# A change to a kernel

A Trainium2 kernel in raw Bass. Each change is traced through the code before it is run; then its result is given, and at the end why.

## The inputs

From the reference program:

~~~python
D_MODEL = 1024
BATCH = 1
SEQ = 1024
DEPTH = 1
DEC_BATCH = 1
DEC_SEQ = 256
PAST_LEN = 128
D_MIX = D_MODEL
HEAD_DIM = 64
D_ATTN = D_MIX // 2
N_HEADS = D_ATTN // HEAD_DIM
N_KV_HEADS = 2
Q_PER_KV = N_HEADS // N_KV_HEADS
D_KV = N_KV_HEADS * HEAD_DIM
D_CONV = D_MIX - D_ATTN
CONV_WIDTH = 31
CONV_PAD = CONV_WIDTH // 2
D_IN = D_ATTN + 2 * D_KV + 2 * D_CONV
N_EXPERTS = 16
CAPACITY_FACTOR = 2
D_EXPERT = D_MODEL
GRID_W = 64
ROPE_THETA = 10000.0
ROPE_AXIS_DIM = HEAD_DIM // 2
Q_BLOCK = 128
EPS = 1e-6
kernel_name = "hybrid_conformer_axialgqa_ec_moe_encoder"
_drawn_inputs = setup_inputs
def setup_inputs(seed: int = 0) -> dict:
    key = jax.random.key(seed)
    ks = jax.random.split(key, 24)
    f32 = jnp.float32
    nrm = lambda k, shape, sc: jax.random.normal(k, shape, f32) * sc
    D = D_MODEL
    return {
        "x_prompt": nrm(ks[0], (BATCH, SEQ, D), 1.0),
        "x_sample": nrm(ks[1], (DEC_BATCH, DEC_SEQ, D), 1.0),
        "c_prompt": nrm(ks[2], (BATCH, D), 1.0),
        "c_sample": nrm(ks[3], (DEC_BATCH, D), 1.0),
        "ada_w": nrm(ks[4], (DEPTH, D, 6 * D), 0.5 * D ** -0.5),
        "ada_b": nrm(ks[5], (DEPTH, 6 * D), 0.02),
        "norm_mix": 1.0 + nrm(ks[6], (DEPTH, D), 0.05),
        "w_in": nrm(ks[7], (DEPTH, D, D_IN), D ** -0.5),
        "q_norm": 1.0 + nrm(ks[8], (DEPTH, HEAD_DIM), 0.05),
        "k_norm": 1.0 + nrm(ks[9], (DEPTH, HEAD_DIM), 0.05),
        "conv_w": nrm(ks[10], (DEPTH, CONV_WIDTH, 1, D_CONV), CONV_WIDTH ** -0.5),
        "conv_b": nrm(ks[11], (DEPTH, D_CONV), 0.02),
        "conv_ln_g": 1.0 + nrm(ks[12], (DEPTH, D_CONV), 0.05),
        "conv_ln_b": nrm(ks[13], (DEPTH, D_CONV), 0.02),
        "w_out": nrm(ks[14], (DEPTH, D_MIX, D), D_MIX ** -0.5),
        "norm_ffn": 1.0 + nrm(ks[15], (DEPTH, D), 0.05),
        "w_router": nrm(ks[16], (DEPTH, D, N_EXPERTS), D ** -0.5),
        "w_gate": nrm(ks[17], (DEPTH, N_EXPERTS, D, D_EXPERT), D ** -0.5),
        "w_up": nrm(ks[18], (DEPTH, N_EXPERTS, D, D_EXPERT), D ** -0.5),
        "w_down": nrm(ks[19], (DEPTH, N_EXPERTS, D_EXPERT, D), D_EXPERT ** -0.5),
    }
def setup_inputs(seed=0):
    import zlib
    import numpy as np
    out = dict(_drawn_inputs(seed))
    spreads = {}
    factors = {'ada_b': 3.94,
     'norm_mix': 6.786,
     'q_norm': 8.0,
     'k_norm': 8.0,
     'conv_b': 8.0,
     'conv_ln_g': 7.046,
     'conv_ln_b': 8.0,
     'norm_ffn': 5.212}
    for name, (base, spread) in spreads.items():
        noise = np.random.default_rng([zlib.crc32(name.encode()), seed]).standard_normal(out[name].shape)
        drawn = base * np.exp(spread * noise) if base else spread * noise
        out[name] = __import__('jax').numpy.asarray(drawn.astype(out[name].dtype))
    for name, factor in factors.items():
        out[name] = (out[name] * factor).astype(out[name].dtype)
    return out
~~~

## The kernel

This version passes the check below. Parts that the changes do not touch are left out, as marked.

~~~python
from contextlib import ExitStack
import numpy as np
import concourse.bass as bass
from concourse import mybir
F32 = mybir.dt.float32
F32R = mybir.dt.float32r
U32 = mybir.dt.uint32
ACT = mybir.ActivationFunctionType
ALU = mybir.AluOpType
AX = mybir.AxisListType
P = 128
D = 1024
KC = D // P
SP_TOK, SS_TOK = 1024, 256
TOK = SP_TOK + SS_TOK
NT = TOK // P
NPAIR = NT // 2
HD = 64
NH = 8
NKV = 2
QPK = NH // NKV
DA = NH * HD
DKV = NKV * HD
DC = D - DA
CC = DC // P
TAPS = 31
# ... lines 27 to 42 left out
PROMPT_TILES = SP_TOK // P
SHIFT1, SCALE1, GATE1, SHIFT2, SCALE2, GATE2 = (i * KC for i in range(6))
ADA_BLOCK = 512
STRIP = 32
ADA_SETS = ((SHIFT1, 4), (GATE1, 4), (SCALE2, 4))
ROW_C, ROW_NMIX, ROW_NFFN, ROW_CB, ROW_LG, ROW_LB, ROW_AB = 0, 16, 24, 32, 36, 40, 44
ROWS = ROW_AB + 48
def encoder_layer(nc, x_p, x_s, c_p, c_s, ada_w, ada_b, norm_mix, w_in, q_norm, k_norm, conv_w, conv_b,
# ... lines 51 to 56 left out
    Z1 = small + 16384
    Z2 = Z1 + 81920
    Z3 = Z2 + 93184
    at = {"small": small}
    def put(name, shape, dt, offset):
        return nc.alloc_sbuf_tensor_at(name, shape, dt, offset=offset)
# ... lines 63 to 68 left out
    ident = keep("ident", [P, P])
# ... lines 70 to 82 left out
    negmax = keep("negmax", [P, 4])
# ... lines 84 to 103 left out
    taps_row = put("taps_row", [TAPS, DC], F32, Z3 + 512)
    gains = put("gains", [P, 2, HD], F32, Z3 + 2560)
    ngains = put("ngains", [P, 2, HD], F32, Z3 + 3072)
    cos_sb = put("cos_sb", [P, 8, HD // 2], F32, Z3 + 4096)
    sin_sb = put("sin_sb", [P, 8, HD // 2], F32, Z3 + 5120)
# ... lines 109 to 115 stand in the diff
    sq = put("sq", [P, 10, HD], F32, Z3 + 15360)
    rot1 = sq
    rot2 = put("rot2", [P, 10, HD], F32, Z3 + 17920)
    sig = put("sig", [P, 2, 2 * P], F32, Z2 + 4096 * (SP_TOK // P - 2))
    ada2_at = [Z1, Z1 + 8192] + [Z1 + 32768 + 8192 * i for i in range(KC - 2)]
    ada2 = [put(f"ada2_{k}", [P, 4 * ADA_BLOCK], F32, ada2_at[k]) for k in range(KC)]
    c_at = (Z3, Z3 + 4096, Z3 + 10240)
    c_t = [put(f"c_t{i}", [P, CC, n], F32, c_at[i]) for i, (_, n) in enumerate(SPANS)]
    w_out_sb = put("w_out_sb", [P, KC, D], F32, Z1)
# ... lines 125 to 133 stand in the diff
    x_again = put("x_again", [P, 2, D], F32, Z1 + 32768)
    x1 = put("x1", [P, 2, D], F32, Z1 + 40960)
    xn2 = put("xn2", [P, 2, D], F32, Z1 + 49152)
    h2_t = put("h2_t", [P, KC, 2 * P], F32, Z2 + 65536)
    w_hi = put("w_hi", [P, KC, D], F32R, Z2)
# ... lines 139 to 161 left out
    STREAM = NPH * KC
    RING = STREAM // 2
# ... lines 164 to 173 left out
    gate2_p = put("gate2_p", [P, D], F32, Z3 + 16384)
# ... lines 175 to 183 left out
    gate2_s = put("gate2_s", [P, D // 4], F32, at["small"])
    bias_rows = put("bias_rows", [8, D // 4], F32, at["small"] + 8192)
    assert at["small"] + 8192 + D <= Z1
    with ExitStack() as ctx:
        two = [ctx.enter_context(nc.psum_tensor(f"banks{2 * i}", [P, 2, 512], F32)) for i in range(4)]
        def bank(k):
            return two[k // 2][:, k % 2, :]
        def sem(name):
            return ctx.enter_context(nc.semaphore(name))
# ... lines 193 to 201 left out
        fills_made = sem("fills_made")
# ... lines 203 to 207 left out
        rows_ready = sem("rows_ready")
# ... lines 209 to 219 left out
        t_free = [sem(f"t_free{i}") for i in range(2)]
# ... lines 221 to 233 left out
        high_ready = sem("high_ready")
        bias_rows_loaded = sem("bias_rows_loaded")
# ... lines 236 to 242 stand in the diff
        turned = sem("turned")
# ... lines 244 to 252 stand in the diff
        var_ready = sem("var_ready")
        root_ready = sem("root_ready")
# ... lines 255 to 263 left out
        mix_gated = sem("mix_gated")
# ... lines 265 to 306 left out
        chunk_used = sem("chunk_used")
# ... lines 308 to 321 left out
        gate2_made = sem("gate2_made")
        gate2_ready = sem("gate2_ready")
        strip_no_made = sem("strip_no_made")
        pe_steps = sem("pe_steps")
        act_steps = sem("act_steps")
        pool_steps = sem("pool_steps")
        turn_at = {}
        n_turns = [0]
# ... lines 330 to 343 left out
        def pair(p):
            return (p + NPAIR - 1) % NPAIR
        def tile(q):
            return 2 * pair(q // 2) + q % 2
# ... lines 348 to 352 left out
        def attention_phases():
            n = 0
            for t0, nt in ((0, SP_TOK // P), (SP_TOK // P, SS_TOK // P)):
                for j in range(NKV):
                    yield j, t0, nt, n
                    n += nt
# ... lines 359 to 376 stand in the diff
            o = P * (q - (PROMPT_TILES, 0, FIRST // P)[s])
            return t_mix[:, :, P * q:P * (q + 1)], t_c[s][:, :, o:o + P]
        block = ctx.enter_context(nc.Block())
        @block.sync
        def _(sp):
            for r, src, n in ((ROW_C, c_p[0], KC), (ROW_C + KC, c_s[0], KC), (ROW_NMIX, norm_mix[0], KC),
                              (ROW_NFFN, norm_ffn[0], KC), (ROW_CB, conv_b[0], CC), (ROW_LG, ln_g[0], CC),
                              (ROW_LB, ln_b[0], CC), (ROW_AB, ada_b[0], 6 * KC)):
                sp.dma_start(rows[r:r + n, :], src.rearrange("(k q) -> k q", q=P)).then_inc(rows_loaded, 16)
            sp.dma_start(taps_row[:, :], conv_w[0, :, 0, :]).then_inc(rows_loaded, 16)
# ... lines 387 to 427 left out
            def load_gate_up(e, h, before=None):
                for i in range(KC // 2):
                    if before is not None:
                        sp.wait_ge(chunk_used, before + KC * h + 2 * i + 2)
                    pair = slice(2 * i, 2 * i + 2)
                    sp.dma_start(raw[h][:, pair, 0:D // 2], gate_view[e, h, :, pair, :]).then_inc(raw_loaded[2 * h + i // 2], 16)
                    sp.dma_start(raw[h][:, pair, D // 2:D], up_view[e, h, :, pair, :]).then_inc(raw_loaded[2 * h + i // 2], 16)
            def load_down(e, before=None):
                for i in range(KC // 2):
                    if before is not None:
                        sp.wait_ge(chunk_used, before + 2 * KC + 2 * i + 2)
                    pair = slice(2 * i, 2 * i + 2)
                    sp.dma_start(raw[2][:, pair, :], down_view[e, :, pair, :]).then_inc(raw_loaded[4 + i // 2], 16)
# ... lines 441 to 447 stand in the diff
                if p == NPAIR - 1:
                    sp.wait_ge(mix_ready, NT)
                    load_gate_up(0, 0)
                for a in range(2):
# ... lines 452 to 454 left out
                    sp.wait_ge(x1_ready, q + 1)
                    sp.dma_start(dst_y[P * a:P * (a + 1), :], x1[:, a, :]).then_inc(y_stored[a], 16)
                    sp.wait_ge(xn2_ready, q + 1)
                    sp.dma_start(dst_n[P * a:P * (a + 1), :], xn2[:, a, :]).then_inc(xn_stored[a], 16)
# ... lines 459 to 466 left out
        def _(pool):
# ... lines 468 to 474 left out
            pool.memset(a_t[:, :, 0:A_PROMPT], 0.0).then_inc(fills_made, 1)
            pool.memset(a_t[:, :, A_PROMPT + SP_TOK:A_SAMPLE], 0.0).then_inc(fills_made, 1)
            pool.memset(a_t[:, :, A_SAMPLE + SS_TOK:A_ROW], 0.0).then_inc(fills_made, 1)
            pool.wait_ge(fills_made, 5)
            for j in range(4):
                if j:
                    pool.wait_ge(strip_no_made, j)
                pool.memset(strip_no[STRIP * j:STRIP * (j + 1), :], float(j)).then_inc(strip_no_made, 1)
            pool.wait_ge(strip_no_made, 4)
            pool.memset(flip[:, :], 0.0).then_inc(flip_made, 1)
# ... lines 485 to 491 stand in the diff
                if q:
                    pool.wait_ge(rotated, q)
                pool.tensor_tensor(sq[:, :, :], qk[a][:, :, :], qk[a][:, :, :], ALU.mult).then_inc(sq_ready, 1)
# ... lines 495 to 498 left out
                for b in range(2):
                    for g, h0, nh in ((0, 0, NH), (1, NH, NKV)):
# ... lines 501 to 528 stand in the diff
            for q in range(NT):
                p, a = q // 2, q % 2
                pool.wait_ge(x_reloaded, 16 * (p + 1))
                pool.wait_ge(mix_gated, q + 1)
                pool.tensor_tensor(x1[:, a, :], x1[:, a, :], x_again[:, a, :], ALU.add).then_inc(x1_ready, 1)
            def fetch(e, n):
                pool.tensor_copy(i_now[:, 0:1], i_top_p[:, bass.ds(e, 1)]).then_inc(idx_copied, 1)
                pool.tensor_copy(i_now[0:CAP_S, 1:2], i_top_s[0:CAP_S, bass.ds(e, 1)]).then_inc(idx_copied, 1)
                pool.wait_ge(idx_copied, n)
                pool.sem_inc(pool_steps, 1)
# ... lines 539 to 545 stand in the diff
            pool.sem_inc(ye_free, 1)
            fetch(0, 2)
            y_s_strips = y_s[0].rearrange("t (j c) -> (t j) c", j=4)
            def expert(e, more):
# ... lines 550 to 553 left out
                pool.tensor_copy(i_now[:, 2:3], i_top_p[:, bass.ds(e, 1)]).then_inc(idx_copied, 1)
                pool.tensor_copy(i_now[:, 3:4], i_row_s[:, bass.ds(e, 1)]).then_inc(idx_copied, 1)
# ... lines 556 to 570 left out
        def _(act):
# ... lines 572 to 592 left out
            def x_out(p, i):
                n = turn_at["x", p] + i
                act.wait_ge(t_ready[n % 2], n // 2 + 1)
                for c in range(2):
                    k = 2 * i + c
                    last = act.activation(h_t[:, (p + 1) % 2, k, :], bank(n % 2)[:, 256 * c:256 * (c + 1)], ACT.Identity,
                                          scale=a1[:, k, group(pair(p)):group(pair(p)) + 1],
                                          bias=mod[:, SHIFT1 + k, group(pair(p)):group(pair(p)) + 1])
# ... lines 601 to 613 left out
            def copies(p, a):
# ... lines 615 to 618 left out
                act.wait_ge(qkv_ready, 2 * q + 1)
# ... lines 620 to 626 stand in the diff
            def sigmoid(p, i):
                n = CC * p + i
                act.wait_ge(u_ready, n + 1)
# ... lines 630 to 636 stand in the diff
            x_out(0, 2)
# ... lines 638 to 662 left out
            def squares(s):
                for c in range(CC):
                    act.wait_ge(centred, CC * s + c + 1)
                    act.activation(sq_c[s][:, c, :], c_t[s][:, c, :], ACT.Square).then_inc(squared, 1)
# ... lines 667 to 671 left out
            def silu_span(s):
                for c in range(CC):
                    act.wait_ge(scaled, CC * s + c + 1)
                    act.activation(c_t[s][:, c, :], c_t[s][:, c, :], ACT.Silu, scale=cols[:, ROW_LG + c:ROW_LG + c + 1],
                                   bias=cols[:, ROW_LB + c:ROW_LB + c + 1]).then_inc(conv_out, 1)
            def gate_row_out(n):
                act.wait_ge(gate_rows_ready, n + 1)
                act.activation(gate1_row[:, n // 2, 512 * (n % 2):512 * (n % 2) + 512], bank(4 + n % 2), ACT.Copy).then_inc(gate_rows_copied, 1)
# ... lines 680 to 686 left out
            copy_rows(2)
# ... lines 688 to 751 stand in the diff
                a = q % 2
# ... lines 753 to 758 left out
                act.activation(xn2[:, a, :], x1[:, a, :], ACT.Square, accum_out=ss_x[:, 0:1]).then_inc(x1_squared, 1)
                act.wait_ge(x1_squared, q + 1)
                act.activation(rt_x[:, 0:1], ss_x[:, 0:1], ACT.Sqrt, scale=1.0 / D, bias=eps_col[:, :]).then_inc(x1_root, 1)
            def h2_out(p):
                if p:
                    act.wait_ge(logits_ready, p)
                for i in range(0, 4, 2):
                    n = 4 * p + i
                    act.wait_ge(t2_ready[n % 2], n // 2 + 1)
                    for c in range(2):
                        k = 2 * i + c
                        last = act.activation(h2_t[:, k, :], bank(4 + n % 2)[:, 256 * c:256 * (c + 1)], ACT.Identity,
                                              scale=a2[:, k, group(p):group(p) + 1],
                                              bias=mod[:, SHIFT2 + k, group(p):group(p) + 1])
# ... lines 773 to 787 left out
                act.activation(v, v, ACT.Exp).then_inc(router_exp, 1)
# ... lines 789 to 797 stand in the diff
            def split_high(e, c):
                ph, k = c // KC, c % KC
                act.wait_ge(raw_loaded[c // 4], (32 if ph == 2 else 64) * (e + 1))
                act.wait_ge(chunk_used, STREAM * e + c + 1)
                act.activation(high[c % RING][:, :], raw[ph][:, k, :], ACT.Copy).then_inc(hi_ready, 1)
# ... lines 803 to 805 left out
            def silu_rows(e, h):
                act.wait_ge(chunk_used, RING + STREAM * e + KC * (h + 1))
# ... lines 808 to 820 left out
            def x_high(e, h):
                act.wait_ge(x_scaled, 2 * e + h + 1)
                act.activation(x_hi[:, 4 * h:4 * h + 4, :], x_full[:, 4 * h:4 * h + 4, :], ACT.Copy).then_inc(x_hi_ready, 1)
            act.wait_ge(mix_ready, NT)
            for c in range(5):
                split_high(0, c)
            for a in range(2):
                act.wait_ge(xn_stored[a], 16 * NPAIR)
# ... lines 829 to 834 stand in the diff
            x_high(0, 1)
# ... lines 836 to 869 left out
        def _(pe):
# ... lines 871 to 987 left out
            def mod_row(out, row, bias_row, c, n):
                m = out.shape[0]
                pe.matmul(out, ident[:, row:row + 1].to_broadcast([P, m]), mod_rows[:, c:c + n], start=True, stop=False)
                for i in range(n // 256):
                    last = pe.matmul(out[:, 256 * i:256 * (i + 1)], ident[0:8, bias_row + i:bias_row + i + 1].to_broadcast([8, m]),
                                     bias_rows[:, :], start=False, stop=(i == n // 256 - 1))
                return last
# ... lines 995 to 1020 left out
            for n in (last_turn - 1, last_turn):
# ... lines 1022 to 1036 stand in the diff
                pe.wait_ge(probs_ready, n + 1)
                kk = nk // 2
                for half in range(2):
                    pe.wait_ge(turn_bank_free, 2 * n + half + 1)
                    for k in range(kk):
# ... lines 1042 to 1099 stand in the diff
                    pe.wait_ge(mix_gated, q - 1)
                attn, conv = tile_parts(mix_lo, c_lo, q)
# ... lines 1102 to 1121 left out
            def route(p):
# ... lines 1123 to 1126 left out
                for k in range(KC):
                    last = pe.matmul(bank(6)[0:NE, 0:2 * P], router[:, k, :], h2_t[:, k, :], start=(k == 0), stop=(k == KC - 1))
# ... lines 1129 to 1135 stand in the diff
                project_out(2 * p, 1)
                if p:
# ... lines 1138 to 1154 left out
            for i in range(HT):
                last = pe.transpose(bank(4)[0:RANKED, P * i:P * (i + 1)], aff_h[:, i, :, :].rearrange("p h e -> p (h e)"), ident[:, :])
            last.then_inc(aff_turned, 1)
# ... lines 1158 to 1169 stand in the diff
            turn_logits(NPAIR - 1, NPAIR)
            pe.wait_ge(aff_ready, 2)
            for t in range(SP_TOK // P, NT):
# ... lines 1173 to 1178 stand in the diff
            for i in range(2):
                last = pe.transpose(bank(0)[:, 2 * RANKED + NE * i:2 * RANKED + NE * (i + 1)],
                                    top_s4[:, i, :, :].rearrange("e j q -> e (j q)"), ident[0:NE, 0:NE])
# ... lines 1182 to 1244 left out
            def expert(e, more):
# ... lines 1246 to 1279 left out
                    strips(e + 1, 0)
                for k in range(4, KC):
# ... lines 1282 to 1288 stand in the diff
            strips(0, 0)
            with pe.Fori(0, NE - 1) as e:
# ... lines 1291 to 1293 left out
        def _(dve):
            dve.wait_ge(cols_turned, 1)
            dve.tensor_copy(cols[:, :], bank(0)[:, 0:ROWS]).then_inc(cols_ready, 1)
            dve.tensor_copy(taps[:, :, :], bank(0)[:, 128:128 + CC * TAPS].rearrange("p (c t) -> p c t", c=CC)).then_inc(cols_ready, 1)
            dve.wait_ge(gains_loaded, 64)
            dve.tensor_scalar(gains[:, 0, :], gains[:, 0, :], HD ** -0.5, None, ALU.mult).then_inc(gains_scaled, 1)
# ... lines 1300 to 1322 left out
            def mod_cols(s, turned=7):
                c0, nb = ADA_SETS[s]
                for j in range(nb):
                    c = c0 + 4 * j
                    bias = cols[:, ROW_AB + c:ROW_AB + c + 4].unsqueeze(2).to_broadcast([P, 4, 2])
# ... lines 1328 to 1382 left out
            def tap(s, c, k):
                o, n = SPANS[s]
                if isinstance(k, int) and k == 0:
                    dve.tensor_scalar(c_t[s][:, c, :], a_t[:, c, o:o + n], taps[:, c, 0:1], cols[:, ROW_CB + c:ROW_CB + c + 1],
                                      ALU.mult, ALU.add).then_inc(conv_done[s], 1)
                else:
                    dve.wait_ge(conv_done[s], k * CC + (c + 1 - CC))
                    dve.scalar_tensor_tensor(out=c_t[s][:, c, :], in0=a_t[:, c, bass.ds(k + o, n)], scalar=taps[:, c, bass.ds(k, 1)],
                                             in1=c_t[s][:, c, :], op0=ALU.mult, op1=ALU.add).then_inc(conv_done[s], 1)
            def some_taps(s, first, last):
                for i in range(first, last):
                    tap(s, i % CC, i // CC)
            BESIDE = 40
            S_TAPS, A_TAPS = ((0, 0), (0, 70), (70, 124), (124, 124), (124, 124)), ((0, 0), (0, 0), (0, 12), (12, 68), (68, 124))
            def beside(p, first, last):
                if p:
                    todo = [(0, i) for i in range(*S_TAPS[p])] + [(1, i) for i in range(*A_TAPS[p])]
                    n = len(todo)
                    for s, i in todo[n * first // BESIDE:n * last // BESIDE]:
                        tap(s, i % CC, i // CC)
            x_out(0, 1)
            x_out(0, 3)
            for p in range(NPAIR):
# ... lines 1406 to 1412 stand in the diff
                    low_out(p - 1, 0, 0)
                    low_out(p - 1, 0, 1)
# ... lines 1415 to 1458 left out
            AHEAD = 7
# ... lines 1460 to 1472 left out
            def maximum(n, h, nk):
                dve.wait_ge(scores_ready, n + 1)
                dve.tensor_reduce(negmax[:, h:h + 1], two[h % 2][:, :, :].rearrange("p b n -> p (b n)")[:, 0:P * nk], AX.X,
                                  ALU.max, negate=True).then_inc(max_ready, 1)
# ... lines 1477 to 1479 left out
            def tile_low(q):
                dve.wait_ge(s_hi_ready, q + 1)
                attn, conv = tile_parts(mix_t, c_t, q)
# ... lines 1483 to 1550 stand in the diff
                a = q % 2
# ... lines 1552 to 1556 left out
                dve.tensor_tensor(x1[:, a, :], two[a][:, :, :].rearrange("p b n -> p (b n)"), gate1_row[:, g, :], ALU.mult).then_inc(mix_gated, 1)
# ... lines 1558 to 1753 left out
def rope_tables():
    pos = np.arange(SP_TOK)
    inv = (10000.0 ** (-np.arange(0, HD // 2, 2, dtype=np.float32) / np.float32(HD // 2))).astype(np.float32)
# ... lines 1757 to 1777 left out
~~~

## The check

Each version is built for the chip and then run in the instruction-level simulator with its race detector on. The run must end, and the outputs must be finite and agree with the reference within bounds. A version can fail by a data race, a semaphore race, a deadlock, NaN or inf, wrong values, a read of memory that it has not written, or a refusal by the build. The simulator fills memory that was never written with NaN and refuses most reads of bytes that still belong to an earlier tile. The race detector takes semaphore waits and drains, with what follows from them, as order. Queue order serves between TensorE's matmuls and transposes, except in the row-tile case below; on another engine it does not order a compute instruction's write after an earlier compute instruction's read, whatever the distance. It also counts as data races, when nothing orders them, two engines on one PSUM bank and 32-partition quadrant, reads included; two matmuls from different row tiles of one tiling mode into one bank and quadrant; and two Pool instructions in which different Q7 cores both read or both write the same 16 partitions, the cores being counted from each operand's start partition. A wait on an engine's compute instruction covers its earlier compute instructions. Most reads of SBUF or PSUM bytes last written under another tensor's name are refused, padding included.

## Change 1, to the kernel above

~~~diff
--- before.py
+++ after.py
@@ -109,7 +109,7 @@
     q_st = put("q_st", [P, NT, NH, P], F32R, Z2)
     k_hi = put("k_hi", [P, NKV, TOK], F32R, Z2 + 40960)
     k_lo = put("k_lo", [P, NKV, TOK], F32R, Z2 + 51200)
-    v_one = put("v_one", [P, NT, NKV, HD + 1], F32, Z2 + 61440)
+    v_rows = put("v_rows", [P, NT, NKV, HD], F32, Z2 + 61440)
     a_t = put("a_t", [P, CC, A_ROW], F32, Z2 + 71680)
     junk = put("junk", [P, 2, 2, D], F32, Z1 + 8192)
     qk = [put(f"qk{i}", [P, 10, HD], F32, Z3 + 10240 + 2560 * i) for i in range(2)]
@@ -125,9 +125,10 @@
     probs = put("probs", [P, 2, SP_TOK], F32, Z1 + 32768)
     probs_t = put("probs_t", [P, KC, QPK, P], F32, Z1 + 40960)
     mix_t = put("mix_t", [P, CC, TOK], F32, Z1 + 57344)
-    q_now = put("q_now", [P, 2, P], F32R, Z1 + 77824)
-    out_rows = put("out_rows", [P, QPK, HD], F32, Z1 + 78848)
-    rsum = put("rsum", [P, QPK, 1], F32, Z1 + 79872)
+    inv_rows = put("inv_rows", [P, 2, P], F32, Z1 + 77824)
+    inv_t = put("inv_t", [QPK, P], F32, Z1 + 78848)
+    sums = put("sums", [P, 2, QPK], F32, Z1 + 79360)
+    inv = put("inv", [P, 2, QPK], F32, Z1 + 79392)
     sq_c = [put(f"sq_c{i}", [P, CC, SPANS[i][1]], F32, o) for i, o in enumerate((Z1 + 16384, Z1 + 20480, Z1 + 45056))]
     rt_c = [put(f"rt_c{i}", [P, SPANS[i][1]], F32, o) for i, o in enumerate((Z1 + 26624, Z1 + 27648, Z2 + 88064))]
     rs_c = [put(f"rs_c{i}", [P, SPANS[i][1]], F32, o) for i, o in enumerate((Z1 + 29184, Z1 + 30208, Z2 + 90624))]
@@ -236,7 +237,6 @@
         gate_rows_ready = sem("gate_rows_ready")
         gate_rows_copied = sem("gate_rows_copied")
         conv_done = [sem(f"conv_done{s}") for s in range(len(SPANS))]
-        q_copied = sem("q_copied")
         scores_ready = sem("scores_ready")
         max_ready = sem("max_ready")
         probs_ready = sem("probs_ready")
@@ -244,9 +244,11 @@
         turn_bank_free = sem("turn_bank_free")
         weighed = sem("weighed")
         sums_inverted = sem("sums_inverted")
-        out_divided = sem("out_divided")
-        out_turned = sem("out_turned")
-        out_copied = sem("out_copied")
+        inv_turned = sem("inv_turned")
+        inv_t_copied = sem("inv_t_copied")
+        inv_spread = sem("inv_spread")
+        inv_rows_copied = sem("inv_rows_copied")
+        mixed = sem("mixed")
         mean_ready = sem("mean_ready")
         centred = sem("centred")
         squared = sem("squared")
@@ -359,18 +361,10 @@
         phases = list(attention_phases())
         STEPS = sum(ph[2] for ph in phases)
         HEADS_ALL = STEPS * QPK
-        def steps_of(eng, nt, step):
-            step(0, True, False)
-            if nt > 2:
-                with eng.Fori(1, nt - 1) as r:
-                    step(r, False, False)
-            step(nt - 1, False, True)
-        def last_tile(i, l, first):
-            j, t0, _, s0 = phases[i]
-            if first:
-                pj, pt0, pnt, _ = phases[i - 1]
-                return s0 - 1, pt0 + pnt - 1, pj
-            return l + (s0 - 1), l + (t0 - 1), j
+        steps = [(j, t0 + l, t0, nt, l) for j, t0, nt, _ in phases for l in range(nt)]
+        assert len(steps) == STEPS
+        def mixed_by(q):
+            return (phases[1][3] + q if q < PROMPT_TILES else phases[3][3] + q - PROMPT_TILES) + 1
         STAT_BANK = (((3, 0, SS_TOK),), ((6, 0, FIRST),), ((1, 0, 512), (3, 512, SP_TOK - FIRST)))
         def tile_parts(t_mix, t_c, q):
             s = 0 if q >= PROMPT_TILES else 1 if q < FIRST // P else 2
@@ -441,7 +435,7 @@
             for p in range(NPAIR):
                 if p == 0:
                     sp.wait_ge(conv_out, 3 * CC)
-                    sp.wait_ge(out_copied, STEPS + 1)
+                    sp.wait_ge(mixed, STEPS)
                 else:
                     sp.wait_ge(x1_ready, 2 * p)
                 sp.dma_start(x_again[:, :, :], x_rows(p)).then_inc(x_reloaded, 16)
@@ -485,7 +479,6 @@
             pool.wait_ge(flip_made, 1)
             pool.affine_select(out=flip[:, :], in_=flip[:, :], compare_op=ALU.not_equal, fill=1.0,
                                base=1 - P, pattern=[[1, P]], channel_multiplier=1).then_inc(flip_made, 1)
-            pool.memset(v_one[:, :, :, HD:HD + 1], 1.0).then_inc(fills_made, 1)
             for q in range(NT):
                 a = q % 2
                 pool.wait_ge(qkv_copied, 2 * q + 2)
@@ -501,28 +494,6 @@
                         t = tab[:, g:g + 1, :, b].to_broadcast([P, nh, HD // 2])
                         last = pool.tensor_tensor(out[:, h0:h0 + nh, :, b], even[:, h0:h0 + nh, :, 1 - b], t, ALU.mult)
                 last.then_inc(rot2_ready, 1)
-            for n in (n_turns[0] - 2, n_turns[0] - 1):
-                pool.wait_ge(t_free[n % 2], n // 2 + 1)
-            pool.wait_ge(rows_ready, 3)
-            def copy_q(n, h, t, head):
-                if n is not None:
-                    pool.wait_ge(scores_ready, n - 1)
-                pool.tensor_copy(q_now[:, h % 2, :], q_st[:, t, head, :]).then_inc(q_copied, 1)
-            j0, t0, _, _ = phases[0]
-            copy_q(None, 0, t0, j0 * QPK)
-            copy_q(None, 1, t0, j0 * QPK + 1)
-            for i, (j, t0, nt, s0) in enumerate(phases):
-                follow = (phases[i + 1][0], phases[i + 1][1]) if i + 1 < len(phases) else None
-                def ahead(l, first, last):
-                    n = (l + s0) * QPK
-                    copy_q(n + 2, 2, l + t0, j * QPK + 2)
-                    copy_q(n + 3, 3, l + t0, j * QPK + 3)
-                    nxt = follow if last else (j, l + (t0 + 1))
-                    if nxt is not None:
-                        nj, tile = nxt
-                        copy_q(n + 4, 0, tile, nj * QPK)
-                        copy_q(n + 5, 1, tile, nj * QPK + 1)
-                steps_of(pool, nt, ahead)
             for span in range(len(SPANS)):
                 pool.wait_ge(conv_done[span], CC * TAPS)
             pool.memset(aff_h[:, :, 1, :], 0.0).then_inc(padding_made, 1)
@@ -539,7 +510,7 @@
                 pool.indirect_dma_start(xg_s[:, :], None, xn_s, bass.IndirectOffsetOnAxis(i_now[0:CAP_S, 1:2], axis=0)).then_inc(gathered_s, 16)
                 pool.indirect_dma_start(xg_p[:, :], None, xn_p, bass.IndirectOffsetOnAxis(i_now[:, 0:1], axis=0)).then_inc(gathered_p, 16)
             pool.wait_ge(top_ready, 5)
-            pool.wait_ge(fills_made, 6)
+            pool.wait_ge(fills_made, 5)
             for a in range(2):
                 pool.wait_ge(xn_stored[a], 16 * NPAIR)
                 pool.wait_ge(y_stored[a], 16 * NPAIR)
@@ -620,7 +591,7 @@
                 act.activation(qk[a][:, 0:NH, :], bank(4 + a).rearrange("p (h d) -> p h d", h=NH), ACT.Copy).then_inc(qkv_copied, 1)
                 act.wait_ge(qkv_ready, 2 * q + 2)
                 act.activation(qk[a][:, NH:NH + NKV, :], bank(6 + a)[:, 0:DKV].rearrange("p (h d) -> p h d", h=NKV), ACT.Copy)
-                act.activation(v_one[:, tile(q), :, 0:HD], bank(6 + a)[:, DKV:2 * DKV].rearrange("p (h d) -> p h d", h=NKV),
+                act.activation(v_rows[:, tile(q), :, :], bank(6 + a)[:, DKV:2 * DKV].rearrange("p (h d) -> p h d", h=NKV),
                                ACT.Copy).then_inc(qkv_copied, 1)
                 act.wait_ge(sq_summed, q + 1)
                 act.activation(rt_q[:, a, :], ss_q[:, a, :], ACT.Sqrt, scale=1.0 / HD, bias=eps_col[:, :]).then_inc(q_root, 1)
@@ -630,7 +601,7 @@
                 if n >= 2:
                     act.wait_ge(u_gated, n - 1)
                 act.activation(sig[:, n % 2, :], bank(2 + n % 2)[:, 256:512], ACT.Sigmoid).then_inc(sig_ready, 1)
-            act.wait_ge(fills_made, 6)
+            act.wait_ge(fills_made, 5)
             square_x(0)
             act.wait_ge(scale_ready, 1)
             x_out(0, 0)
@@ -688,64 +659,68 @@
             act.sem_inc(turn_bank_free, 2)
             def exponent(n, h, nk):
                 act.wait_ge(max_ready, n + 1)
+                if n >= 2 * QPK:
+                    act.wait_ge(sums_inverted, n // QPK - 1)
                 act.activation(probs[:, h % 2, 0:P * nk], two[h % 2][:, :, :].rearrange("p b n -> p (b n)")[:, 0:P * nk], ACT.Exp,
-                               bias=negmax[:, h:h + 1]).then_inc(probs_ready, 1)
+                               bias=negmax[:, h:h + 1], accum_out=sums[:, n // QPK % 2, h:h + 1]).then_inc(probs_ready, 1)
             def probs_out(n, h, nk):
-                act.wait_ge(weighed, n + 1)
+                if n >= QPK:
+                    act.wait_ge(weighed, 2 * (n // QPK - 1) + h // 2 + 1)
                 for half in range(2):
                     act.wait_ge(turned, 2 * n + half + 1)
                     kk = nk // 2
                     act.activation(probs_t[:, kk * half:kk * half + kk, h, :],
                                    bank(4 + half)[:, 0:kk * P].rearrange("p (k q) -> p k q", k=kk), ACT.Copy).then_inc(turn_bank_free, 1)
-            def mix_out(step, t, j):
-                act.wait_ge(out_turned, step + 1)
-                act.sem_inc(act_steps, 1)
-                act.activation(mix_t[:, 2 * j:2 * j + 2, bass.ds(t * P, P)], bank(7)[:, 0:2 * P].rearrange("p (c q) -> p c q", c=2),
-                               ACT.Copy).then_inc(out_copied, 1)
+            def inv_t_out(s):
+                act.wait_ge(inv_turned, s + 1)
+                if s:
+                    act.wait_ge(inv_spread, s)
+                act.activation(inv_t[:, :], bank(6 + s % 2)[0:QPK, 256:256 + P], ACT.Copy).then_inc(inv_t_copied, 1)
+            def inv_rows_out(s):
+                act.wait_ge(inv_spread, s + 1)
+                if s:
+                    act.wait_ge(mixed, s)
+                act.activation(inv_rows[:, :, :], bank(6 + s % 2)[:, 256:256 + 2 * P].rearrange("p (c q) -> p c q", c=2), ACT.Copy).then_inc(inv_rows_copied, 1)
             def high_weights(k):
                 act.wait_ge(w_out_loaded, 16)
-                act.wait_ge(q_copied, SP_TOK // P * NKV * QPK)
+                act.wait_ge(scores_ready, SP_TOK // P * NKV * QPK)
                 act.activation(w_hi[:, k, :], w_out_sb[:, k, :], ACT.Copy).then_inc(w_hi_ready, 1)
             def tile_high(q):
                 if q >= 2:
                     act.wait_ge(mix_ready, q - 1)
-                act.wait_ge(out_copied, (phases[1][3] + q if q < PROMPT_TILES else phases[3][3] + q - PROMPT_TILES) + 2)
+                act.wait_ge(mixed, mixed_by(q))
                 act.wait_ge(conv_out, CC * (1 if q >= PROMPT_TILES else 2 if q < FIRST // P else 3))
                 attn, conv = tile_parts(mix_t, c_t, q)
                 act.activation(s_hi[:, q % 2, 0:CC, :], attn, ACT.Copy)
                 act.activation(s_hi[:, q % 2, CC:KC, :], conv, ACT.Copy).then_inc(s_hi_ready, 1)
             exponent(0, 0, phases[0][2])
-            for i, (j, t0, nt, s0) in enumerate(phases):
-                def soft(l, first, last):
-                    n = (l + s0) * QPK
-                    nxt_nk = nt if not last else phases[i + 1][2] if i + 1 < len(phases) else None
-                    for h in range(QPK):
-                        if h + 1 < QPK:
-                            exponent(n + h + 1, h + 1, nt)
-                        elif nxt_nk is not None:
-                            exponent(n + QPK, 0, nxt_nk)
-                        probs_out(n + h, h, nt)
-                        if h == 2 and not (first and i == 0):
-                            mix_out(*last_tile(i, l, first))
-                if t0 == 0:
-                    steps_of(act, nt, soft)
-                    if j == 0:
-                        silu_span(0)
-                        silu_span(1)
-                else:
-                    soft(0, True, False)
+            for s, (j, t, t0, nt, l) in enumerate(steps):
+                n = s * QPK
+                for h in range(QPK):
+                    if h + 1 < QPK:
+                        exponent(n + h + 1, h + 1, nt)
+                    elif s + 1 < STEPS:
+                        exponent(n + QPK, 0, steps[s + 1][3])
+                    if s and h == 1:
+                        inv_t_out(s - 1)
+                    if s and h == 3:
+                        inv_rows_out(s - 1)
+                    probs_out(n + h, h, nt)
+                if s == PROMPT_TILES - 1:
+                    silu_span(0)
+                    silu_span(1)
+                if t0 and l == 0:
                     for k in range(3 if j == 0 else 2):
                         high_weights(6 * j + k)
-                    soft(1, False, True)
-                    if j == 0:
-                        for k in range(3, 6):
-                            high_weights(k)
-                    if j == 1:
-                        tile_high(0)
-                        tile_high(1)
-                    if j == 0:
-                        squares(2)
-            mix_out(*last_tile(len(phases) - 1, phases[-1][2], False))
+                if t0 and l == 1 and j == 0:
+                    for k in range(3, 6):
+                        high_weights(k)
+                    squares(2)
+                if t0 and l == 1 and j == 1:
+                    tile_high(0)
+                    tile_high(1)
+            inv_t_out(STEPS - 1)
+            inv_rows_out(STEPS - 1)
             root(2)
             silu_span(2)
             def norm2(q):
@@ -789,9 +764,6 @@
             exp_logits(0, aff_h[:, :, 0:3:2, :])
             norm2(2 * NPAIR - 2)
             norm2(2 * NPAIR - 1)
-            act.wait_ge(gate2_made, 1)
-            act.activation(gate2_p[:, :], two[1][:, :, :].rearrange("p b n -> p (b n)"), ACT.Copy).then_inc(gate2_ready, 1)
-            act.activation(gate2_s[:, :], bank(1)[:, 0:D // 4], ACT.Copy).then_inc(gate2_ready, 1)
             h2_out(NPAIR - 1)
             logits_out(NPAIR - 1)
             exp_logits(1, aff_r[:, :, :])
@@ -829,6 +801,9 @@
                 act.wait_ge(y_stored[a], 16 * NPAIR)
             for c in range(5, KC):
                 split_high(0, c)
+            act.wait_ge(gate2_made, 1)
+            act.activation(gate2_p[:, :], two[1][:, :, :].rearrange("p b n -> p (b n)"), ACT.Copy).then_inc(gate2_ready, 1)
+            act.activation(gate2_s[:, :], bank(1)[:, 0:D // 4], ACT.Copy).then_inc(gate2_ready, 1)
             act.wait_ge(top_ready, 5)
             strips_x(0)
             x_high(0, 0)
@@ -1022,15 +997,16 @@
                 pe.wait_ge(t_free[n % 2], n // 2 + 1)
             pe.wait_ge(gate_rows_copied, 4)
             pe.wait_ge(root_ready, 2)
-            def scores(n, h, j, t0, nk, first=False):
-                pe.wait_ge(q_copied, n + 1)
-                if not first:
+            def scores(n):
+                j, t, t0, nk, _ = steps[n // QPK]
+                h = n % QPK
+                if n >= 2:
                     pe.wait_ge(probs_ready, n - 1)
                 k0 = P * t0
                 for c in range(0, P * nk, 512):
                     w = min(512, P * nk - c)
                     for part, ks in enumerate((k_hi, k_lo)):
-                        last = pe.matmul(two[h % 2][:, c // 512, 0:w], q_now[:, h % 2, :], ks[:, j, k0 + c:k0 + c + w],
+                        last = pe.matmul(two[h % 2][:, c // 512, 0:w], q_st[:, t, j * QPK + h, :], ks[:, j, k0 + c:k0 + c + w],
                                          start=(part == 0), stop=(part == 1))
                 last.then_inc(scores_ready, 1)
             def turn_probs(n, h, nk):
@@ -1042,58 +1018,50 @@
                         last = pe.transpose(bank(4 + half)[:, P * k:P * (k + 1)],
                                             probs[:, h % 2, P * (kk * half + k):P * (kk * half + k + 1)], ident[:, :])
                     last.then_inc(turned, 1)
-            def weigh(n, step, h, j, t0, nk):
-                pe.wait_ge(turn_bank_free, 2 * n + 4)
-                if h == 0:
-                    pe.wait_ge(out_divided, step + 1)
+            def weigh(s, pair):
+                j, t, t0, nk, _ = steps[s]
+                pe.wait_ge(turn_bank_free, 2 * (s * QPK + 2 * pair + 1) + 4)
+                if s >= 2 and pair == 0:
+                    pe.wait_ge(mixed, s - 1)
+                o = P * pair
                 for k in range(nk):
-                    last = pe.matmul(bank(6)[:, (HD + 1) * h:(HD + 1) * (h + 1)], probs_t[:, k, h, :], v_one[:, t0 + k, j, :],
-                                     start=(k == 0), stop=(k == nk - 1))
+                    for i in range(2):
+                        last = pe.matmul(bank(6 + s % 2)[HD * i:HD * (i + 1), o:o + P], v_rows[:, t0 + k, j, :], probs_t[:, k, 2 * pair + i, :],
+                                         start=(k == 0), stop=(k == nk - 1))
                 last.then_inc(weighed, 1)
-            def turn_out(step):
-                pe.wait_ge(out_divided, step + 2)
-                pe.wait_ge(out_copied, step + 1)
-                for c in range(2):
-                    last = pe.transpose(bank(7)[:, P * c:P * (c + 1)],
-                                        out_rows[:, 2 * c:2 * c + 2, :].rearrange("q h d -> q (h d)"), ident[:, :])
-                last.then_inc(out_turned, 1)
-            pe.sem_inc(weighed, QPK)
-            pe.sem_inc(out_divided, 1)
-            pe.sem_inc(out_copied, 1)
-            j0, t00, nt0, _ = phases[0]
-            scores(0, 0, j0, t00, nt0, first=True)
-            scores(1, 1, j0, t00, nt0, first=True)
-            for i, (j, t0, nt, s0) in enumerate(phases):
-                def attend(l, first, last):
-                    step = l + s0
-                    n = step * QPK
-                    ahead = (j, t0, nt) if not last else phases[i + 1][0:3] if i + 1 < len(phases) else None
-                    behind = (j, t0, nt) if not first else phases[i - 1][0:3] if i else None
-                    for h in range(QPK):
-                        turn_probs(n + h, h, nt)
-                        if h < 2:
-                            scores(n + h + 2, h + 2, j, t0, nt)
-                        elif ahead is not None:
-                            scores(n + h + 2, h - 2, *ahead)
-                        if h:
-                            weigh(n + h - 1, step, h - 1, j, t0, nt)
-                        elif behind is not None:
-                            weigh(n - 1, step, QPK - 1, *behind)
-                        if h == 2 and behind is not None:
-                            turn_out(l + (s0 - 1))
-                if t0 == 0:
-                    steps_of(pe, nt, attend)
-                elif j == 0:
-                    attend(0, True, False)
-                    pe.wait_ge(probs_ready, s0 * QPK)
+            def turn_inv(s):
+                pe.wait_ge(sums_inverted, s + 1)
+                pe.transpose(bank(6 + s % 2)[0:QPK, 256:256 + P], inv[:, s % 2, :], ident[:, :]).then_inc(inv_turned, 1)
+            def spread_inv(s):
+                pe.wait_ge(inv_t_copied, s + 1)
+                for h in range(QPK):
+                    i, c = h % 2, h // 2
+                    last = pe.matmul(bank(6 + s % 2)[HD * i:HD * (i + 1), 256 + P * c:256 + P * (c + 1)], ident[0:QPK, h:h + 1].to_broadcast([QPK, HD]),
+                                     inv_t[:, :], start=True, stop=True)
+                last.then_inc(inv_spread, 1)
+            scores(0)
+            scores(1)
+            for s, (j, t, t0, nt, l) in enumerate(steps):
+                n = s * QPK
+                for h in range(QPK):
+                    turn_probs(n + h, h, nt)
+                    if s and h == 2:
+                        spread_inv(s - 1)
+                    if n + h + 2 < HEADS_ALL:
+                        scores(n + h + 2)
+                    if s and h == 0:
+                        weigh(s - 1, 1)
+                        turn_inv(s - 1)
+                    if h == 3:
+                        weigh(s, 0)
+                if t0 and j == 0 and l == 0:
+                    pe.wait_ge(probs_ready, s * QPK)
                     mean(2)
-                    attend(1, False, True)
-                else:
-                    attend(0, True, False)
+                if t0 and j == 1 and l == 0:
                     variance(2)
-                    attend(1, False, True)
-            weigh(HEADS_ALL - 1, STEPS - 1, QPK - 1, *phases[-1][0:3])
-            turn_out(STEPS - 1)
+            weigh(STEPS - 1, 1)
+            turn_inv(STEPS - 1)
+            spread_inv(STEPS - 1)
             pe.wait_ge(probs_ready, HEADS_ALL)
             def project_out(q, half):
                 if q >= 2:
@@ -1129,7 +1097,7 @@
                 last.then_inc(logits_ready, 1)
             pe.wait_ge(w_lo_ready, KC)
             pe.wait_ge(root_ready, 3)
-            pe.wait_ge(out_copied, STEPS + 1)
+            pe.wait_ge(mixed, STEPS)
             pe.wait_ge(router_loaded, 16)
             for p in range(NPAIR - 1):
                 project_out(2 * p, 0)
@@ -1158,12 +1126,6 @@
             project_out(2 * NPAIR - 2, 1)
             project_out(2 * NPAIR - 1, 0)
             project_out(2 * NPAIR - 1, 1)
-            pe.wait_ge(mix_gated, NT)
-            for h in range(2):
-                mod_row(two[1][:, h, :], STRIP * (2 + h), 4 + 2 * h, 0, 512)
-            for j in range(4):
-                last = mod_row(bank(1)[STRIP * j:STRIP * (j + 1), 0:256], STRIP * (2 + j // 2) + 1, 4 + j, 256 * (j % 2), 256)
-            last.then_inc(gate2_made, 1)
             pe.wait_ge(aff_copied, 1)
             turn_x1(NPAIR - 1)
             route(NPAIR - 1)
@@ -1173,6 +1135,13 @@
                 o = 256 + P * (t - SP_TOK // P)
                 last = pe.transpose(bank(7)[0:NE, o:o + P], aff_r[:, t - SP_TOK // P, :], ident[:, :])
             last.then_inc(aff_turned, 1)
+            pe.sem_inc(chunk_used, RING)
+            pe.wait_ge(mix_gated, NT)
+            for h in range(2):
+                mod_row(two[1][:, h, :], STRIP * (2 + h), 4 + 2 * h, 0, 512)
+            for j in range(4):
+                last = mod_row(bank(1)[STRIP * j:STRIP * (j + 1), 0:256], STRIP * (2 + j // 2) + 1, 4 + j, 256 * (j % 2), 256)
+            last.then_inc(gate2_made, 1)
             pe.wait_ge(top_float, 4)
             for i in range(2):
                 pe.transpose(bank(0)[:, RANKED * i:RANKED * (i + 1)], top_p[:, i, :], ident[0:RANKED, 0:RANKED])
@@ -1282,7 +1251,6 @@
                     down(e, k)
             pe.wait_ge(top_ready, 5)
             pe.wait_ge(gate2_ready, 2)
-            pe.sem_inc(chunk_used, RING)
             turn_xs(0)
             turn_x_rows(0)
             pe.wait_ge(xs_scaled, 1)
@@ -1406,7 +1374,7 @@
                 if p + 1 < NPAIR:
                     norm_x(p + 1)
                 if p == 1:
-                    dve.wait_ge(fills_made, 6)
+                    dve.wait_ge(fills_made, 5)
                 gate_u(p, 0)
                 beside(p, 0, 4)
                 if p:
@@ -1483,68 +1451,52 @@
                 attn_lo, conv_lo = tile_parts(mix_lo, c_lo, q)
                 dve.tensor_tensor(attn_lo, attn, s_hi[:, q % 2, 0:CC, :].bitcast(F32), ALU.subtract)
                 dve.tensor_tensor(conv_lo, conv, s_hi[:, q % 2, CC:KC, :].bitcast(F32), ALU.subtract).then_inc(s_lo_ready, 1)
-            def divide(step):
-                dve.wait_ge(weighed, step * QPK + 2 * QPK)
-                o = bank(6)[:, 0:QPK * (HD + 1)].rearrange("q (h d) -> q h d", h=QPK)
-                dve.reciprocal(rsum[:, :, :], o[:, :, HD:HD + 1]).then_inc(sums_inverted, 1)
-                dve.wait_ge(sums_inverted, step + 1)
-                dve.tensor_tensor(out_rows[:, :, :], o[:, :, 0:HD], rsum[:, :, :].to_broadcast([P, QPK, HD]), ALU.mult).then_inc(out_divided, 1)
-            maximum(0, 0, phases[0][2])
-            maximum(1, 1, phases[0][2])
-            for i, (j, t0, nt, s0) in enumerate(phases):
-                def between(l, first, last):
-                    n = (l + s0) * QPK
-                    nxt_nk = nt if not last else phases[i + 1][2] if i + 1 < len(phases) else None
-                    def chunks(k, c0, c1):
-                        for c in range(c0, c1):
-                            tap(2, c, k)
-                    def step_taps(m):
-                        if t0:
-                            return
-                        if j == 0:
-                            k = 2 * l + AHEAD
-                            if m == 0:
-                                chunks(k, 0, 3)
-                            elif m == 1:
-                                chunks(k, 3, 4)
-                                chunks(k + 1, 0, 2)
-                            else:
-                                chunks(k + 1, 2, 4)
-                        else:
-                            k = l + (AHEAD + 2 * PROMPT_TILES)
-                            if m == 0:
-                                chunks(k, 0, 2)
-                            elif m == 1:
-                                chunks(k, 2, 3)
-                            else:
-                                chunks(k, 3, 4)
-                    maximum(n + 2, 2, nt)
-                    if not (first and i == 0):
-                        divide(l + (s0 - 1))
-                    step_taps(0)
-                    maximum(n + 3, 3, nt)
-                    step_taps(1)
-                    if nxt_nk is not None:
-                        maximum(n + 4, 0, nxt_nk)
-                    step_taps(2)
-                    if nxt_nk is not None:
-                        maximum(n + 5, 1, nxt_nk)
-                if t0 == 0:
-                    steps_of(dve, nt, between)
-                elif j == 0:
-                    between(0, True, False)
+            def invert(s):
+                dve.wait_ge(probs_ready, QPK * (s + 1))
+                if s >= 2:
+                    dve.wait_ge(inv_turned, s - 1)
+                dve.reciprocal(inv[:, s % 2, :], sums[:, s % 2, :]).then_inc(sums_inverted, 1)
+            def mix(s):
+                j, t = steps[s][0:2]
+                dve.wait_ge(inv_rows_copied, s + 1)
+                dve.wait_ge(weighed, 2 * s + 2)
+                dve.tensor_tensor(mix_t[:, 2 * j:2 * j + 2, P * t:P * (t + 1)], bank(6 + s % 2)[:, 0:2 * P].rearrange("p (c q) -> p c q", c=2),
+                                  inv_rows[:, :, :], ALU.mult).then_inc(mixed, 1)
+            def maximum_of(n):
+                if n < HEADS_ALL:
+                    maximum(n, n % QPK, steps[n // QPK][3])
+            LATE = CC * (TAPS - AHEAD)
+            PROMPT_STEPS = NKV * PROMPT_TILES
+            maximum_of(0)
+            maximum_of(1)
+            for s, (j, t, t0, nt, l) in enumerate(steps):
+                n = s * QPK
+                def step_taps(m):
+                    if t0 == 0:
+                        first, last = (LATE * (3 * s + i) // (3 * PROMPT_STEPS) for i in (m, m + 1))
+                        some_taps(2, CC * AHEAD + first, CC * AHEAD + last)
+                maximum_of(n + 2)
+                if s >= 2:
+                    mix(s - 2)
+                step_taps(0)
+                maximum_of(n + 3)
+                step_taps(1)
+                maximum_of(n + 4)
+                step_taps(2)
+                invert(s)
+                maximum_of(n + 5)
+                if t0 and j == 0 and l == 0:
                     for k in range(3):
                         low_weights(k)
                     centre(2)
-                    between(1, False, True)
+                if t0 and j == 0 and l == 1:
                     for k in range(3, 6):
                         low_weights(k)
-                else:
-                    between(0, True, False)
+                if t0 and j == 1 and l == 0:
                     low_weights(6)
                     low_weights(7)
-                    between(1, False, True)
-            divide(STEPS - 1)
+            mix(STEPS - 2)
+            mix(STEPS - 1)
             tile_low(0)
             tile_low(1)
             def gate_mix(q):
~~~

### Trace

1. Hunks in order.
- `v_one` becomes `v_rows`, 5120 bytes at Z2+61440.
- `q_now`, `out_rows`, `rsum` give way to `inv_rows` (Z1+77824, 1024 bytes), `inv_t` (+78848, 512), `sums` (+79360, 32), `inv` (+79392, 32).
- Four semaphores go, five come.
- `steps` is a static list of 20; `mixed_by` is new.
- SP waits `mixed` 20.
- Pool loses one memset and the `copy_q` block; `fills_made` 6 becomes 5 on Pool, ACT and DVE.
- ACT: `exponent` fills `sums`; `inv_t_out` and `inv_rows_out` read banks 6/7; the loop is unrolled; the gate2 copies move later.
- PE: `scores` reads `q_st`; `weigh`, `turn_inv`, `spread_inv` write bank 6+s%2; the gate2 matmuls move later; the `chunk_used` credit moves earlier.
- DVE: `invert`, `mix`, a new spread of taps.

2. Space and fills. The four new tensors are disjoint and end at Z1+79424, below Z2 = Z1+81920. The passing code waits `fills_made` 5 before the sixth memset; with that memset gone the total is 5, which all three waits ask for.

3. Values. `weigh(s, pair)` writes partitions 64i..64i+63, columns 128·pair, with V transposed times the probabilities of head 2·pair+i. That is the layout `turn_out` produced. `spread_inv` places head h at `i, c = h % 2, h // 2`: its stationary operand picks row h of `inv_t` for 64 output partitions. `mix` therefore multiplies each head by its own reciprocal. Columns 0:512 of the bank are written on all 128 partitions before they are read.

4. Can one accumulation group clear another? The Trainium skill, page "PSUM — Partial Sum Buffer", states that a first matmul clears the written-bits, not the data, over the bank and the quadrants it writes. The interleaved groups i=0 and i=1 sit in quadrants 0-1 and 2-3, so they are independent. Pair 1, `turn_inv` and `spread_inv` start after the earlier group has issued its last matmul, and the same page has matmuls complete in program order. All four `spread_inv` matmuls read partitions 0:4, one row tile.

5. Two engines on bank 6+s%2? The chain for step s:
- `weigh(s,0)` waits `mixed` s-1, meaning `mix(s-2)`, the last reader of this bank, itself behind `inv_rows_out(s-2)`.
- `weigh(s,1)` and `turn_inv(s)` follow on PE; `inv_t_out(s)` waits `inv_turned` s+1, covering both.
- `spread_inv(s)` waits `inv_t_copied` s+1; `inv_rows_out(s)` waits `inv_spread` s+1; `mix(s)` waits `inv_rows_copied` s+1.
For s=2, bank 6 waits `mixed` 1; for s=19, bank 7 waits `mixed` 18. Every hand-over carries a wait. Bank 6's earlier statistics are closed by `pe.wait_ge(root_ready, 2)`.

6. SBUF reuse.
- `sums` slot: exponent 8 waits `sums_inverted` 1, that is `invert(0)`; exponent 79 waits 18.
- `invert(s)` waits `probs_ready` 4s+4 and `inv_turned` s-1.
- `inv_t` waits `inv_spread` s; `inv_rows` waits `mixed` s.
- `probs_t`: n=4,5 wait `weighed` 1 (`weigh(0,0)`), n=6,7 wait 2; n=79 waits 38, `weigh(18,1)`.
- `weigh(0,0)` waits `turn_bank_free` 6: the credit of 2 plus `probs_out` 0 and 1. `weigh(19,1)` waits 162 = 2+160, the final value.
- `probs` and `negmax`: exponent n+2 follows `max_ready`, hence `scores(n+2)`, issued behind `turn_probs(n)`; `scores(n+4)` waits `probs_ready` n+3.

7. A cycle? Step 5, n=20. PE h=0: `weigh(4,1)` needs `probs_out(19)`, behind `inv_rows_out(3)`, which needs `inv_spread` 4 (PE step 4, h=2) and `mixed` 3 (DVE step 4). `turn_inv(4)` needs `invert(4)`, behind `maximum_of(20)`, whose scores were issued in step 4. `spread_inv(4)` at h=2 needs `inv_t_out(4)` at ACT h=1, which needs only PE h=0. `weigh(5,0)` needs `mix(3)`, behind `maximum_of(22)`, scored at h=0. The tail: `mix(18)` needs `inv_rows_out(18)` in ACT step 19; then `inv_rows_out(19)` finds `mixed` 19. At step 16, `maximum_of(69)` is scored before `mean(2)`, and `invert(16)` precedes `low_weights` and `centre(2)`. Each wait points backwards.

8. Taps. LATE = 96 over 48 segments gives 2 each: step 0 runs 28..33, step 15 ends at 28+96 = 124 = CC·TAPS, in rising order as the `conv_done` waits need.

9. `q_st` under `w_hi`. `w_hi` covers Z2..Z2+32768, tiles 0-7 at 4096 bytes each. PE last reads these in `scores(63)`, and `high_weights` waits `scores_ready` 64. Tiles 8 and 9 lie above. The writes of `q_st` are covered by the `t_free` loop that PE runs before `scores(0)`, the same waits Pool held. The operand keeps `q_now`'s dtype, F32R, at a static index.

10. Waits lost with the Pool block. `rows_ready` 3 guarded Z1+77824, inside `ada2_7` (73728..81920). `sums` is first written after `max_ready` 1, hence after `scores(0)` and all earlier PE work, with `gate_rows_copied` 4 waited ahead of it; the other three tensors come later still. The readers of `ada2` are left out. The `aff_h` memset now follows only `conv_done`; its address is left out.

11. Later readers. `mixed_by(0)` = 9, `mix(8)`, which is j=1 for tile 0; `mixed_by(9)` = 20. SP's `x_again` over `probs` waits `mixed` 20, which follows `weighed` 40 and so all of PE's reads of `probs`.

12. gate2. PE writes banks 2, 3 and 1 after `mix_gated` NT and `aff_ready` 2. ACT waits `gate2_made` 1 after `split_high(0, 0..7)`; those wait `chunk_used` 1..8, now credited ahead of the gate2 matmuls, and `raw_loaded`, which SP issues after `mix_ready`. Nothing there waits on gate2, so no cycle forms. While ACT copies, PE's printed transposes go to bank 0, and `pe.wait_ge(gate2_ready, 2)` stands before `turn_xs(0)`. The banks used in lines 1182-1244 are left out.

13. Earlier credit. `split_high` no longer follows `top_ready` 5. Its writes to `high` stay behind `mix_ready` NT for c<5 and `xn_stored`/`y_stored` for c=5..7, and on ACT behind `exp_logits(1)`. The addresses of `high` and `mod_rows` are left out. The credit still precedes every expert matmul on PE, so the counted thresholds are unchanged.

14. Weighing. The printed lines give no certain fault. The riskiest new access is the sharing of bank 6+s%2 by three engines, closed by `pe.wait_ge(mixed, s - 1)` and the chain of step 5. What remains possible is a data race at addresses left out (steps 10, 12, 13). The version is expected to pass.

Verdict before the run: it passes the check (chance of passing: 70 in 100).

### Result

The version passed the check. It also gave the right result on a Trainium2 chip.

## Why change 1 passed

A near version failed with a data race:

~~~text
PsumBankConflict: PSUM bank conflict (core 0): DVE READ(banks6) and the earlier PE WRITE(banks6) both use PSUM bank 6, partitions 0-31, and nothing orders them: the earlier instruction is PE instruction #980 and engine DVE is only synchronized with PE instructions through #970.
Prior Instruction I-3466 :  PE Matmult out=[dt.float32@banks6_set+384:[[1024, 64], [1, 128]]] in=[dt.float32@probs_t_119_set+2304:[[4096, 128], [1, 128]], dt.float32@v_rows_98_set+512:[[1280, 128], [1, 64]]] start_tensor_calc=False stop_tensor_calc=False tile_size=(128, 64) tile_position=(0, 0) 
[cut]
~~~

From that version to this one (the hunks that bear on the fault; 2 others are left out):

~~~diff
--- before.py
+++ after.py
@@ -1024,22 +1024,18 @@
                 if s >= 2 and pair == 0:
                     pe.wait_ge(mixed, s - 1)
-                o = 256 * (s % 2) + P * pair
+                o = P * pair
                 for k in range(nk):
                     for i in range(2):
-                        last = pe.matmul(bank(6)[HD * i:HD * (i + 1), o:o + P], v_rows[:, t0 + k, j, :], probs_t[:, k, 2 * pair + i, :],
+                        last = pe.matmul(bank(6 + s % 2)[HD * i:HD * (i + 1), o:o + P], v_rows[:, t0 + k, j, :], probs_t[:, k, 2 * pair + i, :],
                                          start=(k == 0), stop=(k == nk - 1))
                 last.then_inc(weighed, 1)
             def turn_inv(s):
                 pe.wait_ge(sums_inverted, s + 1)
-                if s:
-                    pe.wait_ge(inv_t_copied, s)
-                pe.transpose(bank(7)[0:QPK, 256:256 + P], inv[:, s % 2, :], ident[:, :]).then_inc(inv_turned, 1)
+                pe.transpose(bank(6 + s % 2)[0:QPK, 256:256 + P], inv[:, s % 2, :], ident[:, :]).then_inc(inv_turned, 1)
             def spread_inv(s):
                 pe.wait_ge(inv_t_copied, s + 1)
-                if s:
-                    pe.wait_ge(inv_rows_copied, s)
                 for h in range(QPK):
                     i, c = h % 2, h // 2
-                    last = pe.matmul(bank(7)[HD * i:HD * (i + 1), P * c:P * (c + 1)], ident[0:QPK, h:h + 1].to_broadcast([QPK, HD]),
+                    last = pe.matmul(bank(6 + s % 2)[HD * i:HD * (i + 1), 256 + P * c:256 + P * (c + 1)], ident[0:QPK, h:h + 1].to_broadcast([QPK, HD]),
                                      inv_t[:, :], start=True, stop=True)
                 last.then_inc(inv_spread, 1)
@@ -1055,6 +1051,6 @@
                         scores(n + h + 2)
                     if s and h == 0:
+                        weigh(s - 1, 1)
                         turn_inv(s - 1)
-                        weigh(s - 1, 1)
                     if h == 3:
                         weigh(s, 0)
@@ -1465,6 +1461,5 @@
                 dve.wait_ge(inv_rows_copied, s + 1)
                 dve.wait_ge(weighed, 2 * s + 2)
-                o = 256 * (s % 2)
-                dve.tensor_tensor(mix_t[:, 2 * j:2 * j + 2, P * t:P * (t + 1)], bank(6)[:, o:o + 2 * P].rearrange("p (c q) -> p c q", c=2),
+                dve.tensor_tensor(mix_t[:, 2 * j:2 * j + 2, P * t:P * (t + 1)], bank(6 + s % 2)[:, 0:2 * P].rearrange("p (c q) -> p c q", c=2),
                                   inv_rows[:, :, :], ALU.mult).then_inc(mixed, 1)
             def maximum_of(n):
~~~

The weak place is PSUM bank 6, where `weigh` writes on PE and `mix` reads on DVE. The near version kept two steps in one bank: `o = 256 * (s % 2) + P * pair` in `bank(6)`. Its wait `pe.wait_ge(mixed, s - 1)` covers `mix(s - 2)` only, so `weigh(s, 1)` could write one half of the bank while `mix(s - 1)` read the other.

The message shows a PE write to `banks6_set+384`, which is 256 + 128: an odd step, pair 1, partitions 0-31 named, against a DVE read of bank 6. The first such pair in program order is `weigh(1, 1)` against `mix(0)`. `mix(0)` waits on `inv_rows_copied` 1 and `weighed` 2, and the `maximum_of(10)` before it orders DVE after PE only through `scores(10)`, which PE issues after `weigh(1, 0)` and before `weigh(1, 1)`.

The rule comes from the Trainium skill, page "PSUM — Partial Sum Buffer": two engines on one bank and quadrant collide even at disjoint columns, so the guard goes by bank, not by address.

The passing version writes `bank(6 + s % 2)`. Step s-1 then lives in the other bank, and `mixed` s-1 names exactly the last reader of the bank about to be written. Within a step, `weigh(s - 1, 1)` now precedes `turn_inv(s - 1)`, so `inv_turned` covers it before ACT reads; `inv_t_copied`, `inv_spread` and `inv_rows_copied` order the rest.

The trace in hindsight. Step 5 decided it: it followed bank 6+s%2 from `weigh(s,0)` through `mix(s)` and found a wait at every hand-over, the place where the near version failed. The recounts agree: 162 = 2+160, `weighed` 38 for n=79, `mixed_by(9)` = 20, taps ending at 124.

Steps 10, 12 and 13 left doubts on left-out lines: the readers of `ada2`, the address of `aff_h`, the expert banks, `high` and `mod_rows`. Step 5's remark on earlier statistics, step 7 at step 16 (`low_weights`, `centre`) and step 9's reliance on `t_free` also rested on unprinted bodies. The pass settles these for the race detector; the chip run gave the right result.

To carry over. When a PSUM result is double-buffered between TensorE and a reading engine, check that the two slots lie in different banks, or different quadrants, not merely different columns, and that the writer's wait names the last reader of the bank it is about to write.
